# Value and query projection loops: one-trip-deeper deferral of the per-head transposes and score products, with the convolution output alternating between two scratch tags

A Trainium2 kernel in Tile, reviewed for correctness before it was run.

## The reference

~~~python
import math
import jax, jax.numpy as jnp
from jax import lax
import numpy as np
D_MODEL = 1024
BATCH = 1
SEQ = 512
DEPTH = 1
N_META = 16
GDN_HEADS = 8
GDN_DK = 128
GDN_DV = 128
CONV_WIDTH = 4
CHUNK = 64
ATT_HEADS = 8
ATT_KV_HEADS = 2
ATT_HD = 128
ATT_GROUP = ATT_HEADS // ATT_KV_HEADS
IDX_HEADS = 8
IDX_HD = 64
TOPK_MAX = 256
Q_BLOCK = 128
ROPE_THETA = 10000.0
D_FF = 4 * D_MODEL
EPS = 1e-6
GDN_QK_W = GDN_HEADS * GDN_DK
GDN_V_W = GDN_HEADS * GDN_DV
ATT_Q_W = ATT_HEADS * ATT_HD
ATT_KV_W = ATT_KV_HEADS * ATT_HD
SPLITS = (GDN_QK_W, GDN_QK_W, GDN_V_W, GDN_V_W, GDN_HEADS, GDN_HEADS,
          ATT_Q_W, ATT_KV_W, ATT_KV_W, IDX_HEADS * IDX_HD, IDX_HD, IDX_HEADS,
          D_MODEL, D_MODEL)
N_IN = sum(SPLITS)
kernel_name = "hybrid_gdn_dsa_gated_block"
def _rmsnorm(x, g):
    xf = x.astype(jnp.float32)
    y = xf * lax.rsqrt(jnp.mean(xf * xf, axis=-1, keepdims=True) + EPS)
    return (y * g.astype(jnp.float32)).astype(x.dtype)
def _l2norm(x):
    return x * lax.rsqrt(jnp.sum(x * x, axis=-1, keepdims=True) + EPS)
def _rope_tables(pos, dim):
    inv = ROPE_THETA ** (-jnp.arange(0, dim, 2, dtype=jnp.float32) / dim)
    ang = pos.astype(jnp.float32)[:, None] * inv[None, :]
    return jnp.cos(ang), jnp.sin(ang)
def _apply_rope(x, cos, sin):
    half = x.shape[-1] // 2
    xf = x.astype(jnp.float32)
    x1, x2 = xf[..., :half], xf[..., half:]
    c = cos[None, :, None, :]
    s = sin[None, :, None, :]
    return jnp.concatenate([x1 * c - x2 * s, x2 * c + x1 * s], axis=-1).astype(x.dtype)
def _causal_conv(x, w):
    K = w.shape[0]
    T = x.shape[1]
    xp = jnp.pad(x, ((0, 0), (K - 1, 0), (0, 0)))
    y = xp[:, 0:T] * w[0]
    for j in range(1, K):
        y = y + xp[:, j:j + T] * w[j]
    return y
def _gated_delta_rule(q, k, v, beta, g):
    B_, T_, H, dk = q.shape
    dv = v.shape[-1]
    C = CHUNK
    pad = (-N_META) % C
    tail = (-(T_ + pad)) % C
    def padf(a):
        return jnp.pad(a, [(0, 0), (pad, tail)] + [(0, 0)] * (a.ndim - 2))
    q, k, v, beta, g = padf(q), padf(k), padf(v), padf(beta), padf(g)
    N = (T_ + pad + tail) // C
    def vec_chunks(a):
        return a.reshape(B_, N, C, H, a.shape[-1]).transpose(0, 3, 1, 2, 4)
    def sc_chunks(a):
        return a.reshape(B_, N, C, H).transpose(0, 3, 1, 2)
    q, k, v = vec_chunks(q), vec_chunks(k), vec_chunks(v)
    beta, g = sc_chunks(beta), sc_chunks(g)
    gc = jnp.cumsum(g, axis=-1)
    tri_incl = jnp.tril(jnp.ones((C, C), dtype=bool))
    tri_strict = jnp.tril(jnp.ones((C, C), dtype=bool), -1)
    decay = jnp.exp(jnp.where(tri_incl, gc[..., :, None] - gc[..., None, :], -jnp.inf))
    kb = k * beta[..., None]
    A = jnp.where(tri_strict, jnp.einsum('bhncd,bhnsd->bhncs', kb, k) * decay, 0.0)
    eye = jnp.eye(C, dtype=jnp.float32)
    Tm = lax.linalg.triangular_solve(A + eye, jnp.broadcast_to(eye, A.shape),
                                     left_side=True, lower=True, unit_diagonal=True)
    u = jnp.einsum('bhncs,bhnse->bhnce', Tm, v * beta[..., None])
    w = jnp.einsum('bhncs,bhnsd->bhncd', Tm, kb * jnp.exp(gc)[..., None])
    attn = jnp.einsum('bhncd,bhnsd->bhncs', q, k) * decay
    q_dec = q * jnp.exp(gc)[..., None]
    k_tail = k * jnp.exp(gc[..., -1:] - gc)[..., None]
    g_last = jnp.exp(gc[..., -1])
    def to_scan(a):
        return jnp.moveaxis(a, 2, 0)
    xs = (to_scan(q_dec), to_scan(attn), to_scan(u), to_scan(w), to_scan(k_tail), to_scan(g_last))
    def step(S, inp):
        qe, at, u_i, w_i, kt, gl = inp
        v_new = u_i - jnp.einsum('bhcd,bhde->bhce', w_i, S)
        o = jnp.einsum('bhcd,bhde->bhce', qe, S) + jnp.einsum('bhcs,bhse->bhce', at, v_new)
        S = S * gl[..., None, None] + jnp.einsum('bhcd,bhce->bhde', kt, v_new)
        return S, o
    S0 = jnp.zeros((B_, H, dk, dv), jnp.float32)
    _, o = lax.scan(step, S0, xs)
    o = o.transpose(1, 0, 3, 2, 4).reshape(B_, N * C, H, dv)
    return o[:, pad:pad + T_]
def _gdn_branch(q, k, v, z, b_raw, a_raw, conv_w, a_log, dt_bias, norm_w):
    B_, T_, _ = q.shape
    dt = q.dtype
    qkv = jax.nn.silu(_causal_conv(jnp.concatenate([q, k, v], axis=-1), conv_w))
    q, k, v = jnp.split(qkv, [GDN_QK_W, 2 * GDN_QK_W], axis=-1)
    q = q.reshape(B_, T_, GDN_HEADS, GDN_DK).astype(jnp.float32)
    k = k.reshape(B_, T_, GDN_HEADS, GDN_DK).astype(jnp.float32)
    v = v.reshape(B_, T_, GDN_HEADS, GDN_DV).astype(jnp.float32)
    q = _l2norm(q) * (GDN_DK ** -0.5)
    k = _l2norm(k)
    beta = jax.nn.sigmoid(b_raw.astype(jnp.float32))
    g = -jnp.exp(a_log.astype(jnp.float32)) * jax.nn.softplus(a_raw.astype(jnp.float32) + dt_bias.astype(jnp.float32))
    o = _gated_delta_rule(q, k, v, beta, g)
    zf = z.reshape(B_, T_, GDN_HEADS, GDN_DV).astype(jnp.float32)
    o = _rmsnorm(o, norm_w) * jax.nn.silu(zf)
    return o.reshape(B_, T_, GDN_V_W).astype(dt)
def _dsa_branch(q, k, v, qi, ki, wi, rope_att, rope_idx, n_visible):
    B_, T_, _ = q.shape
    cos_a, sin_a = rope_att
    cos_i, sin_i = rope_idx
    q = _apply_rope(q.reshape(B_, T_, ATT_HEADS, ATT_HD), cos_a, sin_a)
    k = _apply_rope(k.reshape(B_, T_, ATT_KV_HEADS, ATT_HD), cos_a, sin_a)
    v = v.reshape(B_, T_, ATT_KV_HEADS, ATT_HD)
    qi = _apply_rope(qi.reshape(B_, T_, IDX_HEADS, IDX_HD), cos_i, sin_i)
    ki = _apply_rope(ki.reshape(B_, T_, 1, IDX_HD), cos_i, sin_i)[:, :, 0]
    wi = wi * ((IDX_HEADS * IDX_HD) ** -0.5)
    kv = jnp.concatenate([k, v], axis=-1)
    topk = min(TOPK_MAX, n_visible // 4)
    nb = -(-T_ // Q_BLOCK)
    Tq = nb * Q_BLOCK
    def to_blocks(a):
        a = jnp.pad(a, [(0, 0), (0, Tq - T_)] + [(0, 0)] * (a.ndim - 2))
        return jnp.moveaxis(a.reshape((B_, nb, Q_BLOCK) + a.shape[2:]), 1, 0)
    key_pos = jnp.arange(T_, dtype=jnp.int32)
    def block(args):
        qb, qib, wib, posb = args
        s = jnp.einsum('bqhd,bsd->bqhs', qib, ki)
        s = jnp.einsum('bqhs,bqh->bqs', jax.nn.relu(s), wib).astype(jnp.float32)
        s = jnp.where(key_pos[None, None, :] <= posb[None, :, None], s, -jnp.inf)
        _, idx = lax.top_k(s, topk)
        kv_sel = jax.vmap(lambda a, i: a[i])(kv, idx)
        k_sel, v_sel = jnp.split(kv_sel, 2, axis=-1)
        qg = qb.reshape(B_, Q_BLOCK, ATT_KV_HEADS, ATT_GROUP, ATT_HD)
        logits = jnp.einsum('bqgrd,bqkgd->bqgrk', qg, k_sel).astype(jnp.float32) * (ATT_HD ** -0.5)
        valid = (idx <= posb[None, :, None])[:, :, None, None, :]
        p = jax.nn.softmax(jnp.where(valid, logits, -jnp.inf), axis=-1).astype(v.dtype)
        o = jnp.einsum('bqgrk,bqkgd->bqgrd', p, v_sel)
        return o.reshape(B_, Q_BLOCK, ATT_Q_W)
    pos_blocks = jnp.arange(Tq, dtype=jnp.int32).reshape(nb, Q_BLOCK)
    out = lax.map(block, (to_blocks(q), to_blocks(qi), to_blocks(wi), pos_blocks))
    return jnp.moveaxis(out, 0, 1).reshape(B_, Tq, ATT_Q_W)[:, :T_]
def setup_inputs(seed: int = 0) -> dict:
    key = jax.random.key(seed)
    ks = jax.random.split(key, 20)
    f32 = jnp.float32
    def nrm(k, shape, scale):
        return jax.random.normal(k, shape, f32) * scale
    def gain(k, shape):
        return 1.0 + 0.02 * jax.random.normal(k, shape, f32)
    dt = jnp.exp(jax.random.uniform(ks[5], (DEPTH, GDN_HEADS), f32, math.log(1e-3), math.log(1e-1)))
    return {
        "x": jax.random.normal(ks[0], (BATCH, SEQ, D_MODEL), f32),
        "meta_tokens": nrm(ks[1], (N_META, D_MODEL), 1.0),
        "pre_mix_norm": gain(ks[2], (DEPTH, D_MODEL)),
        "w_in": nrm(ks[3], (DEPTH, D_MODEL, N_IN), D_MODEL ** -0.5),
        "conv_w": nrm(ks[4], (DEPTH, CONV_WIDTH, 2 * GDN_QK_W + GDN_V_W), CONV_WIDTH ** -0.5),
        "a_log": jnp.log(jax.random.uniform(ks[6], (DEPTH, GDN_HEADS), f32, 1.0, 16.0)),
        "dt_bias": jnp.log(jnp.expm1(dt)),
        "gdn_norm": gain(ks[7], (DEPTH, GDN_DV)),
        "w_branch_gdn": nrm(ks[8], (DEPTH, GDN_V_W, D_MODEL), GDN_V_W ** -0.5),
        "w_branch_dsa": nrm(ks[9], (DEPTH, ATT_Q_W, D_MODEL), ATT_Q_W ** -0.5),
        "w_out": nrm(ks[10], (DEPTH, D_MODEL, D_MODEL), D_MODEL ** -0.5),
        "post_mix_norm": gain(ks[11], (DEPTH, D_MODEL)),
        "pre_mlp_norm": gain(ks[12], (DEPTH, D_MODEL)),
        "w_up": nrm(ks[13], (DEPTH, D_MODEL, D_FF), D_MODEL ** -0.5),
        "w_down": nrm(ks[14], (DEPTH, D_FF, D_MODEL), D_FF ** -0.5),
        "post_mlp_norm": gain(ks[15], (DEPTH, D_MODEL)),
    }
def reference(x, meta_tokens, pre_mix_norm, w_in, conv_w, a_log, dt_bias, gdn_norm,
              w_branch_gdn, w_branch_dsa, w_out, post_mix_norm, pre_mlp_norm, w_up, w_down,
              post_mlp_norm):
    B_, L, _ = x.shape
    meta = jnp.broadcast_to(meta_tokens.astype(x.dtype)[None], (B_, N_META, D_MODEL))
    h = jnp.concatenate([meta, x], axis=1)
    T_ = h.shape[1]
    pos = jnp.arange(T_, dtype=jnp.int32)
    rope_att = _rope_tables(pos, ATT_HD)
    rope_idx = _rope_tables(pos, IDX_HD)
    split_at = [int(i) for i in np.cumsum(SPLITS)[:-1]]
    for l in range(DEPTH):
        n = _rmsnorm(h, pre_mix_norm[l])
        proj = jnp.einsum('btd,dn->btn', n, w_in[l])
        (gq, gk, gv, gz, gb, ga, aq, ak, av, iq, ik, iw, gate_a, gate_b) = jnp.split(proj, split_at, axis=-1)
        y_gdn = _gdn_branch(gq, gk, gv, gz, gb, ga, conv_w[l], a_log[l], dt_bias[l], gdn_norm[l])
        y_dsa = _dsa_branch(aq, ak, av, iq, ik, iw, rope_att, rope_idx, L)
        merged = (jax.nn.sigmoid(gate_a) * jnp.einsum('btv,vd->btd', y_gdn, w_branch_gdn[l])
                  + jax.nn.sigmoid(gate_b) * jnp.einsum('btv,vd->btd', y_dsa, w_branch_dsa[l]))
        mix = jnp.einsum('btd,de->bte', merged, w_out[l])
        h = h + _rmsnorm(mix, post_mix_norm[l])
        n2 = _rmsnorm(h, pre_mlp_norm[l])
        u = jnp.square(jax.nn.relu(jnp.einsum('btd,df->btf', n2, w_up[l])))
        h = h + _rmsnorm(jnp.einsum('btf,fd->btd', u, w_down[l]), post_mlp_norm[l])
    return h[:, N_META:]
_drawn_inputs = setup_inputs
def setup_inputs(seed=0):
    import zlib
    import numpy as np
    out = dict(_drawn_inputs(seed))
    spreads = {}
    factors = {'gdn_norm': 3.797, 'post_mix_norm': 3.79, 'pre_mlp_norm': 13.824, 'post_mlp_norm': 17.705}
    for name, (base, spread) in spreads.items():
        noise = np.random.default_rng([zlib.crc32(name.encode()), seed]).standard_normal(out[name].shape)
        drawn = base * np.exp(spread * noise) if base else spread * noise
        out[name] = __import__('jax').numpy.asarray(drawn.astype(out[name].dtype))
    for name, factor in factors.items():
        out[name] = (out[name] * factor).astype(out[name].dtype)
    return out
~~~

## The kernel before

This version passed the check below.

Parts that the change does not touch are left out, as marked.

~~~python
import math
from contextlib import ExitStack
import numpy as np
import concourse.bass as bass
import concourse.tile as tile
from concourse import mybir
from concourse._compat import with_exitstack
F32 = mybir.dt.float32
F32R = mybir.dt.float32r
I32 = mybir.dt.int32
AF = mybir.ActivationFunctionType
ALU = mybir.AluOpType
AX = mybir.AxisListType
PSUM = bass.MemoryType.PSUM
DRAM = bass.MemoryType.DRAM
P = 128
D = 1024
KT = D // P
NM = 16
L = 512
T = NM + L
HT = T // 2
NH = 8
NT = L // P
DFF = 4096
EPS = 1e-6
BIG = 1e30
TOPK = 128
IDX_H = 8
IDX_D = 64
S4 = {"a": 4 * T, "b": 4 * L}
@with_exitstack
def hybrid_block(ctx: ExitStack, tc: tile.TileContext, io: dict):
    nc = tc.nc
    V, S, G, TE = nc.vector, nc.scalar, nc.gpsimd, nc.tensor
    def pool(name, bufs=1, stack=ctx, **kw):
        return stack.enter_context(tc.tile_pool(name=name, bufs=bufs, **kw))
# ... lines 38 to 49 left out
    def ptile(name, p=None):
        return (p or pp).tile([P, 512], F32, tag="ps", name=name)
    def stile(name):
        return ptile(name, sp)
    def const(name, shape, dt=F32, tag=None):
        return cst.tile(shape, dt, tag=tag or name, name=name)
# ... lines 56 to 58 left out
    tri1 = wk.tile([P, 2, P], F32, tag="tb", name="tri1", bufs=2)
# ... lines 60 to 73 left out
    def wload(src, n, name, room=None):
        raw = wp.tile([P, 1024], F32, tag="raw", name=f"raw_{name}", bufs=2)
        nc.sync.dma_start(raw[:, :n], src)
        if room is None:
            room = [wp.tile([P, 1024], F32R, tag="hl", name=f"{x}_{name}", bufs=5) for x in ("hi", "lo")]
        hi, lo = room
        S.copy(hi[:, :n], raw[:, :n])
        V.tensor_tensor(lo[:, :n], raw[:, :n], f(hi[:, :n]), ALU.subtract)
        return hi, lo
    def rsqrt(out, a, shape, tag):
        p, n = shape
        y, t, h = (wk.tile([P, 40], F32, tag=f"rs_{x}", name=f"{x}_{tag}")[:p, :n] for x in "yth")
# ... lines 86 to 99 left out
    nhi = npool.tile([P, KT, T], F32R, name="nhi")
    nlo = npool.tile([P, KT, T], F32R, name="nlo")
    rb = const("rb", [P, T])
    sqs = wk.tile([P, T], F32, tag="ca", name="sqs", bufs=2)
    xr = slots.tile([P, KT, T], F32, tag="s1", name="xr")
    sq = [slots.tile([P, 4096], F32, tag=("s5", "s6")[x], name=f"sq{x}")[:, : 4 * T].rearrange("p (k t) -> p k t", t=T) for x in range(2)]
    for k in range(KT):
# ... lines 107 to 111 left out
        if k in (0, 2, 4):
            G.tensor_tensor(sq[k // 4][:, k % 4, :], xr[:, k, :], xr[:, k, :], ALU.mult)
        else:
            S.activation(sq[k // 4][:, k % 4, :], xr[:, k, :], AF.Square)
        if k:
            V.tensor_tensor(sqs, sqs if k > 1 else sq[0][:, 0, :], sq[k // 4][:, k % 4, :], ALU.add)
    def token_scales():
        ssn = stile("ssn")
# ... lines 120 to 128 left out
        def rows():
            pb, pc = stile("pb"), stile("pc")
            for t in range(5):
                c, n = tokcols(t)
                dg = wk.tile([P, P], F32, tag="cb", name=f"dg{t}", bufs=2)
# ... lines 134 to 141 left out
    marks, todo = [], []
    def later(keep=0, part=None):
        while len(todo) > keep:
            if part is None:
# ... lines 146 to 149 left out
    def proj_a(w, name, moving=None, m=P, full=True, first=0):
# ... lines 151 to 153 left out
        n2 = (T - first) // 2
        parts = [(ptile(f"pa_{name}_{i}"), first + i * n2, n2) for i in range(2)] if full else [(ptile(f"pa_{name}"), 0, L)]
        for pt, c, n in parts:
            for k in range(KT):
                ws, ms = slice(k * m, (k + 1) * m), slice(base + c, base + c + n)
# ... lines 159 to 161 left out
                if k == KT - 1:
                    marks.append(mark)
        return parts
    misc = const("misc", [96, T])
    G.memset(misc[64:96, :], 0.0)
# ... lines 167 to 179 left out
    scale_rows()
    def small(name, n=5):
        return const(name, [P, n, NH])
    beta, gg, t1, t2, t3 = (small(x) for x in ("beta", "gg", "t1", "t2", "t3"))
    S.activation(t1, sc[:, :, 0:8], AF.Tanh, scale=0.5)
    V.tensor_scalar(beta, t1, 1.0, 0.5, ALU.add, ALU.mult)
    V.tensor_tensor(gg, sc[:, :, 8:16], dtb.rearrange("p (o h) -> p o h", o=1).to_broadcast([P, 5, NH]), ALU.add)
    negabs(t1, gg)
    S.activation(t1, t1, AF.Exp)
    V.tensor_scalar(t2, t1, 2.0, None, ALU.add)
    V.reciprocal(t2, t2)
    V.tensor_tensor(t1, t1, t2, ALU.mult)
    V.tensor_tensor(t2, t1, t1, ALU.mult)
    V.tensor_scalar(t3, t2, 1.0 / 17, None, ALU.mult)
    for d in (15, 13, 11, 9, 7, 5, 3):
        V.scalar_tensor_tensor(t3, t3, 1.0 / d, t2, ALU.add, ALU.mult)
    V.scalar_tensor_tensor(t3, t3, 1.0, t1, ALU.add, ALU.mult)
    V.tensor_scalar(gg, gg, 0.0, None, ALU.max)
    V.scalar_tensor_tensor(gg, t3, 2.0, gg, ALU.mult, ALU.add)
    ea = const("ea", [P, NH])
    S.activation(ea, alog, AF.Exp)
    V.scalar_tensor_tensor(gg, gg, -1.0, ea.rearrange("p (o h) -> p o h", o=1).to_broadcast([P, 5, NH]), ALU.mult, ALU.mult)
    gcp = stile("gcp")
    g4 = gg[:, 1:5, :].rearrange("p a b -> p (a b)")
    TE.matmul(gcp[:, 8:40], tri, g4, start=True, stop=True)
    TE.matmul(gcp[:NM, 0:8], tri[:NM, :NM], gg[:NM, 0, :], start=True, stop=True)
    TE.matmul(gcp[:, 48:80], ones, g4, start=True, stop=True)
    TE.matmul(gcp[:NM, 40:48], ones[:NM, :NM], gg[:NM, 0, :], start=True, stop=True)
    gc, gl = small("gc"), small("gl")
    for dst, o in ((gc, 0), (gl, 40)):
        G.memset(dst[:, 0, :], 0.0)
        V.tensor_copy(dst[:, 1:5, :], gcp[:, o + 8 : o + 40])
        V.tensor_copy(dst[:NM, 0, :], gcp[:NM, o : o + 8])
    egc, egl, kts = small("egc"), small("egl"), small("kts")
    S.activation(egc, gc, AF.Exp)
    S.activation(egl, gl, AF.Exp)
    V.tensor_tensor(kts, gl, gc, ALU.subtract)
    last_exp = S.activation(kts, kts, AF.Exp)
    gtp = stile("gtp")
    TE.transpose(gtp[:32, 0:P], gc[:, 1:5, :].rearrange("p a b -> p (a b)"), ident)
    TE.transpose(gtp[:NH, P : P + NM], gc[:NM, 0, :], ident[:NM, :NM])
    gts = wk.tile([32, P + NM], F32, tag="cb", name="gts", bufs=2)
    V.tensor_copy(gts[:, 0:P], gtp[:32, 0:P])
    V.tensor_copy(gts[:NH, P : P + NM], gtp[:NH, P : P + NM])
    gcd = dr.tile([32, P], F32, name="gcd")
    gcdm = dr.tile([NH, NM], F32, name="gcdm")
    G.dma_start(gcd, gts[:, 0:P])
    G.dma_start(gcdm, gts[:NH, P : P + NM])
    E = slots.tile([P, 32, P], F32, tag="s2", name="E")
    for h in range(NH):
        G.dma_start(E[:, 4 * h : 4 * h + 4, :], gcd.rearrange("(o j h) c -> h o j c", o=1, h=NH)[h].broadcast_to([P, NT, P]))
    zsp = cst.tile([P, 1024], F32, tag="st", name="zsp", bufs=2)[:NM]
    Em, Lmm = (zsp[:, o : o + P].rearrange("p (h s) -> p h s", s=NM) for o in (768, 896))
    G.dma_start(Em, gcdm.rearrange("(o a) b -> o a b", o=1).broadcast_to([NM, NH, NM]))
    V.tensor_tensor(Em, Em, gc[:NM, 0, :].rearrange("p (h o) -> p h o", o=1).to_broadcast([NM, NH, NM]), ALU.subtract)
    negabs(Em, Em)
    def decay_abs(h):
        e = E[:, 4 * h : 4 * h + 4, :]
        V.tensor_tensor(e, e, gc[:, 1:5, h : h + 1].to_broadcast([P, NT, P]), ALU.subtract)
        negabs(e, e)
    silu = []
    def conv(g, c0, parts_of, out, name, wide=False):
        if wide:
            both = wk.tile([P, 2, T], F32, tag="tb", name=f"cb_{name}", bufs=2)
            cv, y = both[:, 0, :], both[:, 1, : T - c0]
        else:
            cv = wk.tile([P, T], F32, tag="cv", name=f"cv_{name}", bufs=2)
            y = wk.tile([P, T], F32, tag="y", name=f"cy_{name}", bufs=2)[:, : T - c0]
        for pt, c, n in parts_of:
            S.copy(cv[:, c : c + n], pt[:, :n])
        f0 = parts_of[0][1]
        V.tensor_tensor(cv[:, f0:], cv[:, f0:], rb[:, f0:], ALU.mult)
        S.activation(y, cv[:, c0:], AF.Copy, scale=convw[:, g, 3:4])
        for s in range(1, 4):
            o = max(c0, s)
            V.scalar_tensor_tensor(y[:, o - c0 :], cv[:, o - s : T - s], convw[:, g, 3 - s : 4 - s], y[:, o - c0 :], ALU.mult, ALU.add)
        with tc.issue_after(last_exp.ins):
            silu.append(S.activation(y if out is None else out, y, AF.Silu))
        return y
    kT = slots.tile([P, NH, T], F32, tag="s1", name="kT")
    ssk = const("ssk", [P, 2, 5, 4])
    G.memset(ssk[:, :, 0, :], 1.0)
    rk = const("rk", [P, 2, 5, 4])
    a1, a2, a3 = (small(x) for x in ("a1", "a2", "a3"))
    LD = 4 * (32 * P + 32)
    ld = [dr.tile([16, LD], F32, name=f"ld{x}") for x in range(2)]
    lam = slots.tile([P, 4096], F32, tag="s6", name="lam")
    lhs = slots.tile([P, 32, P], F32, tag="s3", name="lhs")
    lt = lam[:, 0:1024].rearrange("p (r s) -> p r s", s=32)
    XL = lam[:, 1024:3072].rearrange("p (i c) -> p i c", c=64)
    L1 = lam[:, 3072:4096].rearrange("p (i c) -> p i c", c=32)
    def keys(h):
        w = wload(io["w_k"][h], 1024, f"k{h}")
        parts = proj_a(w, f"k{h}")
        later(1, 0)
        sq = conv(8 + h, 0, parts, kT[:, h, :], f"k{h}", wide=h % 4 > 1)
        S.activation(sq, kT[:, h, :], AF.Square)
        todo.append(lambda: key_norms(h, sq))
    def key_norms(h, sq):
        ps = stile(f"kss{h}")
        for t in range(5):
            c, n = tokcols(t)
            TE.matmul(ps[:n, t : t + 1], sq[:, c : c + n], one, start=True, stop=True)
        x = h // 4
        S.copy(ssk[:, x, 1:5, h % 4], ps[:, 1:5])
        S.copy(ssk[:NM, x, 0, h % 4 : h % 4 + 1], ps[:NM, 0:1])
    def products(x):
        nonlocal last_exp
        h0 = 4 * x
        if x == 0:
            with tc.issue_after(silu[-1].ins):
                for h in range(NH):
                    e = E[:, 4 * h : 4 * h + 4, :]
                    last_exp = S.activation(e, e, AF.Exp)
                last_exp = S.activation(Em, Em, AF.Exp)
        hh = slice(h0, h0 + 4)
        V.tensor_scalar(ssk[:, x], ssk[:, x], EPS, None, ALU.add)
        rsqrt(rk[:, x].rearrange("p a b -> p (a b)"), ssk[:, x].rearrange("p a b -> p (a b)"), (P, 20), f"k{x}")
        V.tensor_tensor(a2[:, :, hh], rk[:, x], beta[:, :, hh], ALU.mult)
        V.tensor_tensor(a1[:, :, hh], a2[:, :, hh], rk[:, x], ALU.mult)
        V.scalar_tensor_tensor(a3[:, :, hh], a1[:, :, hh], -1.0, egc[:, :, hh], ALU.mult, ALU.mult)
        for h in range(h0, h0 + 4):
            gp = stile(f"gp{h}")
            for j in range(NT):
                kt = kT[:, h, NM + j * P : NM + (j + 1) * P]
                TE.matmul(gp[:, j * P : (j + 1) * P], kt, kt, start=True, stop=True)
            for j in range(NT):
                V.scalar_tensor_tensor(lhs[:, 4 * h + j, :], gp[:, j * P : (j + 1) * P], a1[:, 1 + j, h : h + 1], E[:, 4 * h + j, :], ALU.mult, ALU.mult)
        ii = slice(16 * x, 16 * x + 16)
# ... lines 309 to 313 left out
                G.tensor_copy(L1[r2, ii, :], lhs[r2, ii, r1])
            G.tensor_copy(XL[64:128, ii, :], lhs[64:128, ii, 0:64])
    for h in range(NH):
        keys(h)
        if h > 3:
            decay_abs(2 * h - 8)
            decay_abs(2 * h - 7)
    products(0)
    def products_lead():
        gpm = stile("gpm")
        for h in range(NH):
            TE.matmul(gpm[:NM, h * NM : (h + 1) * NM], kT[:, h, 0:NM], kT[:, h, 0:NM], start=True, stop=True)
        for h in range(NH):
            V.scalar_tensor_tensor(Lmm[:, h, :], gpm[:NM, h * NM : (h + 1) * NM], a1[:NM, 0, h : h + 1], Em[:, h, :], ALU.mult, ALU.mult)
    xd = dr.tile([32, 4, 32, 32], F32, name="xd")
    yd = dr.tile([32, 4, 32, 32], F32, name="yd")
    lm_ = dr.tile([NH, NM, NM], F32, name="lm_")
    ym_ = dr.tile([NH, NM, NM], F32, name="ym_")
    def substitute(nlane, n, lt, x, tmp):
        G.memset(x, 0.0)
        G.memset(x.rearrange("p a b -> p (a b)")[:, 0 : n * n : n + 1], 1.0)
        for s in range(n - 1):
            a, b = n - 1 - s, s + 1
            tv = tmp[:, : a * b].rearrange("p (a b) -> p a b", b=b)
            V.tensor_tensor(tv, lt[:, s + 1 :, s : s + 1].to_broadcast([nlane, a, b]), x[:, s : s + 1, :b].to_broadcast([nlane, a, b]), ALU.mult)
            V.tensor_tensor(x[:, s + 1 :, :b], x[:, s + 1 :, :b], tv, ALU.subtract)
            yield
        V.tensor_copy(tmp.rearrange("p (a b) -> p a b", b=n), x.rearrange("p a b -> p b a"))
    Ym = const("Ym", [NM, NH, NM])
    Y = [slots.tile([P, S4[x]], F32, tag=f"s4{x}", name=f"Y{x}")[:, :2048].rearrange("p (i c) -> p i c", c=P) for x in "ab"]
    def inverse():
        lx, ltmp = (wk.tile([P, 1024], F32, tag="tb", name=f"sub{x}", bufs=2) for x in range(2))
        xl = lx.rearrange("p (a b) -> p a b", b=32)
        for x in range(2):
            G.memset(Y[x], 0.0)
        G.memset(XL[0:32, :, 32:64], 0.0)
        yield from substitute(P, 32, lt, xl, ltmp)
        G.dma_start(yd.rearrange("i b r s -> (i b) (r s)"), ltmp)
        G.dma_start(xd.rearrange("i b r s -> (i b) (r s)"), lx)
        for b in (2, 0, 1, 3):
            r = slice(32 * b, 32 * b + 32)
            for x in range(2):
                G.dma_start(Y[x][r, :, r], yd[16 * x : 16 * x + 16, b].rearrange("i s c -> s i c"))
            if b < 3:
                G.dma_start((XL[r, :, r] if b < 2 else L1[r]), xd[:, b].rearrange("i r s -> r i s"))
        yield
        zl, zx = (zsp[:NH, o : o + 256].rearrange("p (a b) -> p a b", b=NM) for o in (0, 256))
        G.dma_start(zl, lm_)
        zt = zsp[:NH, 512:768]
        yield from substitute(NH, NM, zl, zx, zt)
        G.dma_start(ym_.rearrange("h s c -> h (s c)"), zt)
        G.dma_start(Ym, ym_.rearrange("h s c -> s h c"))
    inv = inverse()
    def advance(n):
        for _ in range(n):
            next(inv, None)
    vb = slots.tile([P, 32, P], F32, tag="s5", name="vb")
    vbm = cst.tile([NM, NH, P], F32, tag="st", name="vbm", bufs=2)
    for h in range(NH):
        w = wload(io["w_v"][h], 1024, f"v{h}")
        parts = proj_a(w, f"v{h}")
        later(1, 1)
        vT = conv(16 + h, 0, parts, None, f"v{h}")
        if h == 1:
            products(1)
            products_lead()
            G.dma_start(lm_.rearrange("h r s -> r h s"), Lmm)
            G.affine_select(E, E, pattern=[[0, 32], [1, P]], compare_op=ALU.is_ge, fill=0.0, base=0, channel_multiplier=-1)
        advance(3 if h > 3 else 0)
        def value_rows(h=h, vT=vT):
            ps, pm = stile(f"vtp{h}"), stile(f"vtm{h}")
            for j in range(NT):
                TE.transpose(ps[:, j * P : (j + 1) * P], vT[:, NM + j * P : NM + (j + 1) * P], ident)
            TE.transpose(pm[:NM, 0:P], vT[:, 0:NM], ident)
            for j in range(NT):
                S.mul(vb[:, 4 * h + j, :], ps[:, j * P : (j + 1) * P], a2[:, 1 + j, h : h + 1])
            S.mul(vbm[:, h, :], pm[:NM, 0:P], a2[:NM, 0, h : h + 1])
        todo.append(value_rows)
    qT = slots.tile([P, NH, L], F32, tag="s3", name="qT")
    ssq = const("ssq", [P, NT, NH])
    for h in range(NH):
        w = wload(io["w_q"][h], 1024, f"q{h}")
        q = qT[:, h, :]
        parts = proj_a(w, f"q{h}", first=NM - 4)
        later(1, 1)
        sq = conv(h, NM, parts, q, f"q{h}")
        S.activation(sq, q, AF.Square)
        def scores(h=h, q=q, sq=sq):
            ps = stile(f"qss{h}")
            for j in range(NT):
                TE.matmul(ps[:, j : j + 1], sq[:, j * P : (j + 1) * P], one, start=True, stop=True)
            S.copy(ssq[:, :, h], ps[:, 0:NT])
            pa = stile(f"qk{h}")
            for j in range(NT):
                c = j * P
                TE.matmul(pa[:, c : c + P], kT[:, h, NM + c : NM + c + P], q[:, c : c + P], start=True, stop=True)
            e = E[:, 4 * h : 4 * h + 4, :]
            V.tensor_tensor(e, pa.rearrange("p (j c) -> p j c", c=P), e, ALU.mult)
        todo.append(scores)
        advance(5)
    later()
    rq, rqq = small("rq", NT), small("rqq", NT)
    advance(60)
    V.tensor_scalar(ssq, ssq, EPS, None, ALU.add)
    rsqrt(rq.rearrange("p a b -> p (a b)"), ssq.rearrange("p a b -> p (a b)"), (P, 32), "q")
    V.tensor_scalar(rq, rq, float(P) ** -0.5, None, ALU.mult)
    V.scalar_tensor_tensor(rqq, rq, 1.0 / P, rq, ALU.mult, ALU.mult)
    def rows_part(pt, pairs, lhs, t, cs, first=True, last=True):
        for i, (c, (hi, lo)) in enumerate(pairs):
            for kk in range(2):
                lh, ll = lhs(2 * c + kk, t)
                whi, wlo = (a.rearrange("p (k d) -> p k d", k=2)[:, kk, cs] for a in (hi, lo))
                beg, end = first and i + kk == 0, last and i == len(pairs) - 1 and kk == 1
                TE.matmul(pt, lh, whi, start=beg, stop=False)
                TE.matmul(pt, lh, wlo, start=False, stop=False)
                TE.matmul(pt, ll, whi, start=False, stop=end)
    def proj_half(src, name, lhs, evac, chunks=4, room=lambda: None, order=range(NT)):
        pts = [stile(f"{name}{t}") for t in range(4)]
        for c in range(chunks):
            w = wload(src[c], 1024, f"{name}{c}", room())
            for t in order:
                rows_part(pts[t], [(c, w)], lhs, t, slice(0, 512), c == 0, c == chunks - 1)
        for t in order:
            evac(pts[t], t)
    def proj_rows(src, name, lhs, evac, done, more, room):
        proj_half(src[0], f"{name}a", lhs, lambda pt, t: evac(pt, t, 0, 512, 0))
        ws = [(c, wload(src[1, c], 1024, f"{name}b{c}", room[c])) for c in range(4)]
        for t in range(NT):
            pt = ptile(f"{name}b{t}")
            rows_part(pt, ws, lhs, t, slice(0, 512))
            evac(pt, t, 512, 512, 1)
            done(t, 2)
            if t:
                more(t - 1)
        more(NT - 1)
    gnh = const("gnh", [P, P])
    G.dma_start(gnh, io["gdn_norm"].broadcast_to([P, P]))
    zn = slots.tile([P, NT, D], F32, tag="s6", name="zn")
    def z_products():
        for hf in range(4):
            ws = [wload(io["w_z"][hf, c], 1024, f"z{hf}{c}") for c in range(2)]
            for t in range(NT):
                pt = ptile(f"pb_z{hf}{t}")[:, :256]
                ts = slice(NM + t * P, NM + (t + 1) * P)
                for k in range(KT):
                    whi, wlo = (a[:, (k % 4) * 256 : (k % 4) * 256 + 256] for a in ws[k // 4])
                    TE.matmul(pt, nhi[:, k, ts], whi, start=(k == 0), stop=False)
# ... lines 461 to 464 left out
                zg = wk.tile([P, T], F32, tag=("y", "cv")[t % 2], name=f"zg{hf}{t}", bufs=2)[:, :256]
# ... lines 466 to 480 left out
    Mt = wk.tile([P, 1024], F32, tag="tb", name="Mt", bufs=2)
# ... lines 482 to 504 left out
    for qd in range(4):
        pm, py = stile(f"pm2{qd}"), stile(f"py2{qd}")
        M2 = wk.tile([64, 512], F32, tag="tb", name=f"M2{qd}", bufs=2)
# ... lines 508 to 519 left out
    def ktok(cols, n, col, h0, name):
# ... lines 521 to 523 left out
        kt = wk.tile([P, 512], F32, tag="cc", name=f"kt{name}", bufs=2)[:n].rearrange("p (a b) -> p a b", b=P)
# ... lines 525 to 528 left out
    def recurrence():
        st = cst.tile([P, NH, P], F32, tag="st", name="st_m", bufs=2)
        grp = (0, 4)
        kt = [ktok(slice(0, NM), NM, 0, h0, f"m{h0}") for h0 in grp]
        for a, h0 in enumerate(grp):
# ... lines 534 to 536 left out
            wsb = wk.tile([P, 512], F32, tag="cb", name=f"wm{h0}", bufs=2)[:NM]
# ... lines 538 to 541 left out
        for j in range(NT):
            last = j == NT - 1
            c = slice(NM + j * P, NM + (j + 1) * P)
            st2 = None if last else cst.tile([P, NH, P], F32, tag="st", name=f"st_{j}", bufs=2)
            sso = wk.tile([P, NH], F32, tag="sso", name=f"sso{j}", bufs=2)
            osb = wk.tile([P, NH, P], F32, tag="tb", name=f"osb{j}", bufs=2)
# ... lines 548 to 552 left out
            for h0 in grp:
                R[h0] = wk.tile([P, 512], F32, tag="ca", name=f"R{j}{h0}", bufs=2)
# ... lines 555 to 557 left out
            for h0 in grp:
# ... lines 559 to 561 left out
                wsb[h0] = wk.tile([P, 512], F32, tag="cb", name=f"w{j}{h0}", bufs=2)
# ... lines 563 to 578 left out
            for h0 in grp:
# ... lines 580 to 583 left out
                V.tensor_tensor(o, po, o, ALU.add)
                sq = R[h0]
                S.activation(sq, o, AF.Square)
                V.tensor_reduce(sso[:, h0 : h0 + 4], sq.rearrange("p (a b) -> p a b", b=P), AX.X, ALU.add)
            st = st2
            V.tensor_tensor(sso, sso, rqq[:, j, :], ALU.mult)
            V.tensor_scalar(sso, sso, EPS, None, ALU.add)
            ro = wk.tile([P, NH], F32, tag="ro", name=f"ro{j}", bufs=2)
# ... lines 592 to 601 left out
    def rope_tables(name):
        tb = wk.tile([P, 2, T], F32, tag="tb", name=f"tb_{name}", bufs=2)
# ... lines 604 to 607 left out
    def rope(parts, tb, half, base, out, name, np_=P):
        for pt, c, n in parts:
            u = wk.tile([P, T], F32, tag="y", name=f"ru_{name}{c}", bufs=2)
# ... lines 611 to 619 left out
    ik = cst.tile([P, 2, T], F32R, tag="st", name="ik", bufs=2)
    ikr = wk.tile([P, T], F32, tag="cv", name="ikr", bufs=2)
# ... lines 622 to 626 left out
    iq = slots.tile([P, 8, L], F32R, tag="s1", name="iq")
    def index_queries(m):
        w = wload(io["w_iq"][m], 1024, f"iq{m}")
        r = wk.tile([P, T], F32, tag="cv", name=f"iqr{m}", bufs=2)[:, :L]
# ... lines 631 to 639 left out
    ak = slots.tile([P, S4["a"]], F32R, tag="s4a", name="ak").rearrange("p (x g t) -> p x g t", x=2, g=2)
    mask = slots.tile([P, S4["b"]], F32, tag="s4b", name="mask")[:, : sum(nks)]
    def index_scores(i):
        nk = nks[i]
        parts = [(0, nk)] if nk <= 512 else [(0, nk // 2), (nk // 2, nk // 2)]
        acc = mask[:, offs[i] : offs[i] + nk]
        for h in range(IDX_H):
            qs = slice(i * P, (i + 1) * P)
            r = wk.tile([P, T], F32, tag="ca", name=f"ir{i}{h}", bufs=2)[:, :nk]
            for o, n in parts:
                ps = stile(f"is{i}{h}{o}")
                TE.matmul(ps[:, :n], iq[:, h, qs], ik[:, 0, o : o + n], start=True, stop=False)
# ... lines 652 to 664 left out
    yhi = slots.tile([P, NH, L], F32R, tag="s3", name="yhi")
    ylo = slots.tile([P, NH, L], F32R, tag="s2", name="ylo")
    mg = slots.tile([P, KT, L], F32, tag="s5", name="mg")
# ... lines 668 to 683 left out
    av = [cst.tile([P, 5, 256], F32R, tag="st", name=f"av{x}", bufs=2) for x in range(2)]
    V.memset(misc, 0.0)
    S.copy(av[0][0:96, 4, :], misc[:, 0:256])
    for g in range(2):
        w = wload(io["w_ak"][g], 1024, f"ak{g}")
        r = wk.tile([P, T], F32, tag="cv", name=f"akr{g}", bufs=2)
        rope(proj_a(w, f"ak{g}"), tba, 64, 0, r, f"ak{g}")
        split(ak[:, 0, g, :], ak[:, 1, g, :], r)
    for g in range(2):
        w = wload(io["w_av"][g], 1024, f"av{g}")
        vT = wk.tile([P, T], F32, tag="cv", name=f"avT{g}", bufs=2)
        for pt, c, n in proj_a(w, f"av{g}"):
            V.tensor_tensor(vT[:, c : c + n], pt[:, :n], rb[:, c : c + n], ALU.mult)
        ps, pm = stile(f"avp{g}"), stile(f"avm{g}")
        for t in range(4):
            TE.transpose(ps[:, t * P : (t + 1) * P], vT[:, NM + t * P : NM + (t + 1) * P], ident)
        TE.transpose(pm[:NM, 0:P], vT[:, 0:NM], ident)
        gs = slice(g * P, (g + 1) * P)
        split(av[0][:, 0:4, gs], av[1][:, 0:4, gs], ps.rearrange("p (a b) -> p a b", b=P))
# ... lines 703 to 706 left out
    def queries(g, r_):
        if r_ == 0:
            aq.append(slots.tile([P, 2, 4, L], F32R, tag=("s6", "s3")[g], name=f"aq{g}"))
        w = wload(io["w_aq"][4 * g + r_], 1024, f"aq{g}{r_}")
        query_done(g, r_, proj_a(w, f"aq{g}{r_}", full=False))
    def query_done(g, r_, parts):
        a = aq[g]
        r = wk.tile([P, T], F32, tag="cv", name=f"aqr{g}{r_}", bufs=2)[:, :L]
        rope(parts, tba, 64, NM, r, f"aq{g}{r_}")
        split(a[:, 0, r_, :], a[:, 1, r_, :], r)
    for r_ in range(4):
        queries(0, r_)
    for i in range(NT):
        nk = nks[i]
        mk = mask[:, offs[i] : offs[i] + nk]
        m8 = wk.tile([P, 8], F32, tag="m8", name=f"m8{i}", bufs=2)
        if i == 0:
            rev = wk.tile([P, 512], F32, tag="cc", name="rev", bufs=2)[:, :nk]
# ... lines 725 to 737 left out
    lms = slots.tile([P, 2, 4, T], F32, tag="s1", name="lms")
    scale = float(P) ** -0.5
    pm3 = [wk.tile([P, 512], F32R, tag="cc", name=f"pm3{x}", bufs=2)[0:96, :] for x in range(2)]
    for x in range(2):
        S.copy(pm3[x], misc[:, 0:512])
    sgb = slots.tile([P, KT, L], F32, tag="s2", name="sgb")
    aq.append(slots.tile([P, 2, 4, L], F32R, tag="s3", name="aq1"))
# ... lines 745 to 769 left out
    def softmax(g, i):
        nk = nks[i]
        parts = [(0, nk)] if nk <= 512 else [(0, nk // 2), (nk // 2, nk // 2)]
        qs = slice(i * P, (i + 1) * P)
        a = aq[g]
        lm = lms[:, i % 2, :, :nk]
        mx = wk.tile([P, 3, 4], F32, tag="mx", name=f"mx{i}{g}", bufs=2)
        for r_ in range(4):
            with after_piece():
                init = -3.0e38
                for pi, (o, n) in enumerate(parts):
                    ps = stile(f"as{i}{g}{r_}{o}")
                    TE.matmul(ps[:, :n], a[:, 0, r_, qs], ak[:, 0, g, o : o + n], start=True, stop=False)
# ... lines 783 to 792 left out
        nm, sm, rs = (wk.tile([P, 4], F32, tag=x, name=f"{x}{i}{g}", bufs=2) for x in ("nm", "sm", "rs"))
        V.tensor_scalar(nm, mx[:, len(parts) - 1, :], -scale, None, ALU.mult)
        for r_ in range(4):
            S.activation(lm[:, r_, :], lm[:, r_, :], AF.Exp, bias=nm[:, r_ : r_ + 1], scale=scale, accum_out=sm[:, r_ : r_ + 1])
# ... lines 797 to 808 left out
    def values(g, i, lm):
# ... lines 810 to 813 left out
        for t in range(i + 2):
# ... lines 815 to 828 left out
            else:
                ph = wk.tile([P, 512], F32R, tag="ca", name=f"ph{i}{g}{t}", bufs=2)
                pl = wk.tile([P, 512], F32R, tag="cb", name=f"pl{i}{g}{t}", bufs=2)
# ... lines 832 to 852 left out
    mhi = slots.tile([P, KT, L], F32R, tag="s1", name="mhi")
    mlo_ = [slots.tile([P, S4[x]], F32R, tag=f"s4{x}", name=f"mlo{x}")[:, :2048].rearrange("p (k t) -> p k t", t=L) for x in "ab"]
    mlo = [mlo_[k // 4][:, k % 4, :] for k in range(KT)]
    for m in range(KT):
# ... lines 857 to 865 left out
        tm = wk.tile([P, T], F32, tag="y", name=f"tm{m}", bufs=2)[:, :L]
# ... lines 867 to 869 left out
    h2 = slots.tile([P, NT, D], F32, tag="s3", name="h2")
    gx = slots.tile([P, 4, D], F32, tag="s5", name="gx")
# ... lines 872 to 877 left out
    xs = slots.tile([P, NT, D], F32, tag="s6", name="xs")
# ... lines 879 to 881 left out
    def rms(out, a, t, sc_, name):
        v = wk.tile([P, 1], F32, tag="rv", name=f"rv_{name}", bufs=2)
# ... lines 884 to 888 left out
    def root(out, v, name):
        y, t, h = (wk.tile([P, 1], F32, tag=f"rt_{x}", name=f"{x}_{name}", bufs=2) for x in "yth")
# ... lines 891 to 895 left out
    def mix_done(t, n):
        r1 = wk.tile([P, 1], F32, tag="r1", name=f"r1{t}", bufs=2)
# ... lines 898 to 902 left out
    bop = {x: mp.tile([P, 2, 4, 256], F32R, name=f"bop{x}") for x in ("B11", "B21", "B22", "T1")}
    F = [cst.tile([P, 1024], F32, tag="st", name=f"F0{x}", bufs=2) for x in range(2)] + [wk.tile([P, 1024], F32, tag="tb", name=f"F1{x}", bufs=2) for x in range(2)]
    def fblock(b, t):
        return F[2 * b + t // 2][:, 512 * (t % 2) : 512 * (t % 2) + 512].rearrange("p (k t) -> p k t", t=P)
    def operand(x, t_, src):
        nonlocal last_n2
        if x == "B12" and x not in bop:
            t = slots.tile([P, 2, 2, 4, 256], F32R, tag="s1", name="b12t2")
# ... lines 911 to 924 left out
    def token_sums():
# ... lines 926 to 935 left out
        t4 = [cst.tile([P, 1024], F32R, tag="st", name=f"t4{x}", bufs=2) for x in range(2)]
# ... lines 937 to 941 left out
    def mlp_scale():
        sm = wk.tile([P, NT], F32, tag="s1", name="s1n", bufs=2)
# ... lines 944 to 949 left out
    def o_evac(pt, t, c0, n, i):
        cs = slice(c0, c0 + n)
        V.tensor_tensor(h2[:, t, cs], pt, gpost[:, cs], ALU.mult)
        jk = wk.tile([P, T], F32, tag="ca", name=f"jk{i}{t}", bufs=2)[:, :n]
# ... lines 954 to 956 left out
    room = quarters_of(slots.tile([P, 4, 1024], F32R, tag="s2", name="oroom"))
    proj_rows(io["w_out"], "o", lambda k, t: (mhi[:, k, t * P : (t + 1) * P], mlo[k][:, t * P : (t + 1) * P]), o_evac, mix_done, mix_more,
              (room[0:2], room[2:4], None, None))
    gfin = [wk.tile([P, 512], F32, tag="cc", name=f"gfin{x}", bufs=2) for x in range(2)]
    for x in range(2):
        G.dma_start(gfin[x], io["post_mlp_norm"][:, 512 * x : 512 * x + 512].broadcast_to([P, 512]))
    acc_ = [slots.tile([P, S4[x]], F32, tag=f"s4{x}", name=f"macc{x}")[:, :2048].rearrange("p (t d) -> p t d", d=D) for x in "ab"]
    acc = [acc_[t // 2][:, t % 2, :] for t in range(NT)]
    ss3 = const("ss3", [P, NT, 4])
    NG = DFF // 512
# ... lines 967 to 969 left out
    def pair(name):
# ... lines 971 to 975 left out
        hi = wp.tile([P, 1024], F32R, tag="hl", name=f"hi_{name}", bufs=5)
        return [hi, side["lo"] if x == 2 and "lo" in side else wp.tile([P, 1024], F32R, tag="hl", name=f"lo_{name}", bufs=5)]
    def up_block(i, k, g):
        return io["w_up"][4 * g + 2 * i : 4 * g + 2 * i + 2, :, 512 * k : 512 * k + 512].rearrange("m p c -> p m c")
    def load(raw, i, k, g):
        nc.sync.dma_start(raw.rearrange("p (m c) -> p m c", m=2), up_block(i, k, g))
    def parts(raw, room):
        split(room[0], room[1], raw)
        return room
    def product(pt, w, b, start):
        b = [x.rearrange("p (k t) -> p k t", t=256) for x in b] if isinstance(b, list) else [b[:, 0], b[:, 1]]
# ... lines 987 to 992 left out
    def copied(pt, tag, name):
        t = wk.tile([P, T], F32, tag=tag, name=name, bufs=2)[:, :L]
        S.copy(t, pt)
        return t
    def hidden(g, i, j, a, b=None):
        u = wk.tile([P, T], F32, tag="y", name=f"u{g}{i}{j}", bufs=2)[:, :L]
# ... lines 999 to 1006 left out
    def up_plain(g):
        early = quarters_of(slots.tile([P, 4, 1024], F32R, tag="s2", name="eroom"))
        ws = [wload(io["w_up"][4 * g + m], 1024, f"up{g}{m}", (early[0:2], early[2:4], None, None)[m]) for m in range(4)]
        us[g] = slots.tile([P, 2, 4, L], F32R, tag="s6", name=f"u{g}")
# ... lines 1011 to 1022 left out
    def up(g):
        nm = f"up{g}"
        if g == 1:
            R = {"21": gx[:, 2, :], "22": gx[:, 3, :]}
            for x in ("11", "12"):
                R[x] = wp.tile([P, 1024], F32, tag="raw", name=f"raw_{nm}{x}", bufs=2)
        else:
            R = {x: side["R"][:, i, :] for i, x in enumerate(("11", "12", "21", "22"))}
        if "S" not in side:
            side["S"] = wk.tile([P, 1024], F32, tag="tb", name="Ssum", bufs=2)
            side["lo"] = wk.tile([P, 1024], F32R, tag="tb", name="lo_side", bufs=2)
# ... lines 1034 to 1036 left out
        X = ptile(f"{nm}X")
        product(X, parts(R["11"], pair(f"{nm}A11")), bop["B11"], True)
        E1 = copied(X, "cb", f"E1{g}")
        us[g] = slots.tile([P, 2, 4, L], F32R, tag="s2", name=f"u{g}")
        V.tensor_tensor(s_, R["21"], R["22"], ALU.add)
        Y = ptile(f"{nm}Y")
        product(Y, parts(s_, pair(f"{nm}S1")), bop["T1"], True)
        E5 = copied(Y, "ca", f"E5{g}")
        V.tensor_tensor(s_, s_, R["11"], ALU.subtract)
        product(X, parts(s_, pair(f"{nm}S2")), bop["T2"], False)
        U = copied(X, "cv", f"U{g}")
        V.tensor_tensor(s_, R["12"], s_, ALU.subtract)
        product(Y, parts(s_, pair(f"{nm}S4")), bop["B22"], False)
        hidden(g, 0, 1, U, Y)
        V.tensor_tensor(R["21"], R["11"], R["21"], ALU.subtract)
        product(X, parts(R["21"], pair(f"{nm}S3")), bop["T3"], False)
        hidden(g, 1, 1, E5, X)
        Z = ptile(f"{nm}Z")
        product(Z, parts(R["12"], pair(f"{nm}A12")), bop["B21"], True)
        hidden(g, 0, 0, E1, Z)
        product(X, parts(R["22"], pair(f"{nm}A22")), bop["T4"], False)
        hidden(g, 1, 0, X)
    def lhs(gs):
# ... lines 1060 to 1062 left out
    def down(gs):
# ... lines 1064 to 1070 left out
        for hf in range(2):
            c0 = 2 * (gs[0] % 2)
            n = 2 * len(gs)
            proj_half(io["w_down"][g // 2][hf][c0 : c0 + n], f"d{g}{hf}", lhs(gs), lambda pt, t: evac(pt, t, hf), n, lambda: pair("d"), (2, 3, 0, 1))
    def down_last(g):
        def d_evac(pt, t, c0, n, i, end):
            a = acc[t][:, c0 : c0 + n]
            V.tensor_tensor(a, a, pt, ALU.add)
            jk = wk.tile([P, T], F32, tag="ca", name=f"jd{i}{t}", bufs=2)[:, :n]
            if end:
                V.tensor_tensor_reduce(out=jk, in0=a, in1=a, scale=1.0, scalar=0.0, op0=ALU.mult, op1=ALU.add, accum_out=ss3[:, t, i : i + 1])
            else:
                S.activation(jk, a, AF.Square, accum_out=ss3[:, t, i : i + 1])
            G.tensor_tensor(a, a, gfin[c0 // 512][:, c0 % 512 : c0 % 512 + n], ALU.mult)
        def out(t, n):
            r3 = wk.tile([P, 1], F32, tag="r1", name=f"r3{t}", bufs=2)
# ... lines 1087 to 1110 left out
    side["pair"] = quarters_of(slots.tile([P, 4, 1024], F32R, tag="s5", name="side_pair"))[0:2]
    turn = 3
    side["R"] = slots.tile([P, 4, 1024], F32, tag="s6", name="R")
# ... lines 1114 to 1121 left out
def layout(x, meta_tokens, pre_mix_norm, w_in, conv_w, a_log, dt_bias, gdn_norm, w_branch_gdn, w_branch_dsa, w_out,
           post_mix_norm, pre_mlp_norm, w_up, w_down, post_mlp_norm):
    def cols(w, c0, n, width=P):
        k = w.shape[0] // P
        a = np.asarray(w)[:, c0 : c0 + n * width].reshape(k, P, n, width)
        return a.transpose(2, 1, 0, 3).reshape(n, P, k * width)
    w = np.asarray(w_in)[0]
# ... lines 1129 to 1144 left out
    def table(dim):
# ... lines 1146 to 1150 left out
        return np.stack([np.tile(np.concatenate([c, c]), (r, 1)), np.tile(np.concatenate([-s, s]), (r, 1))], axis=1).astype(np.float32)
# ... lines 1152 to 1161 left out
OUT = "out"
def kernel(**inputs):
# ... lines 1164 to 1167 left out
    io = {k: nc.dram_tensor(k, a.shape, mybir.dt.from_np(a.dtype), kind="ExternalInput").ap() for k, a in arrays.items()}
    io[OUT] = nc.dram_tensor(OUT, (L, D), F32, kind="ExternalOutput").ap()
# ... lines 1170 to 1174 left out
~~~

## The change

The work that follows each convolution in the value and query loops (the transposes in `value_rows`, the norm and `kT`·q products in `scores`) is held back one head longer. It may also issue after the first half of the current projection rather than the second, so TensorE does not wait for a convolution that is still running on the other engines. Three convolution outputs are then alive at once, so `conv` takes a `room` argument and the heads alternate between tags `y` and `ca`, which have two buffers each. The first two value heads keep the shorter queue so that the last key norms are emitted before `products(1)`.

~~~diff
--- before.py
+++ after.py
@@ -237,15 +237,15 @@
         e = E[:, 4 * h : 4 * h + 4, :]
         V.tensor_tensor(e, e, gc[:, 1:5, h : h + 1].to_broadcast([P, NT, P]), ALU.subtract)
         negabs(e, e)
     silu = []
-    def conv(g, c0, parts_of, out, name, wide=False):
+    def conv(g, c0, parts_of, out, name, wide=False, room="y"):
         if wide:
             both = wk.tile([P, 2, T], F32, tag="tb", name=f"cb_{name}", bufs=2)
             cv, y = both[:, 0, :], both[:, 1, : T - c0]
         else:
             cv = wk.tile([P, T], F32, tag="cv", name=f"cv_{name}", bufs=2)
-            y = wk.tile([P, T], F32, tag="y", name=f"cy_{name}", bufs=2)[:, : T - c0]
+            y = wk.tile([P, T], F32, tag=room, name=f"cy_{name}", bufs=2)[:, : T - c0]
         for pt, c, n in parts_of:
             S.copy(cv[:, c : c + n], pt[:, :n])
         f0 = parts_of[0][1]
         V.tensor_tensor(cv[:, f0:], cv[:, f0:], rb[:, f0:], ALU.mult)
@@ -371,10 +371,10 @@
     vbm = cst.tile([NM, NH, P], F32, tag="st", name="vbm", bufs=2)
     for h in range(NH):
         w = wload(io["w_v"][h], 1024, f"v{h}")
         parts = proj_a(w, f"v{h}")
-        later(1, 1)
-        vT = conv(16 + h, 0, parts, None, f"v{h}")
+        later(1 if h < 2 else 2, 0)
+        vT = conv(16 + h, 0, parts, None, f"v{h}", room=("y", "ca")[h % 2])
         if h == 1:
             products(1)
             products_lead()
             G.dma_start(lm_.rearrange("h r s -> r h s"), Lmm)
@@ -394,10 +394,10 @@
     for h in range(NH):
         w = wload(io["w_q"][h], 1024, f"q{h}")
         q = qT[:, h, :]
         parts = proj_a(w, f"q{h}", first=NM - 4)
-        later(1, 1)
-        sq = conv(h, NM, parts, q, f"q{h}")
+        later(2, 0)
+        sq = conv(h, NM, parts, q, f"q{h}", room=("y", "ca")[h % 2])
         S.activation(sq, q, AF.Square)
         def scores(h=h, q=q, sq=sq):
             ps = stile(f"qss{h}")
             for j in range(NT):
~~~

## The check

The check is the build for the chip, then a run in the instruction-level simulator with its race detector on. The run must end, and the outputs must be finite and agree with the reference within bounds. The ways it can end:

A. it passes
B. a data race: two accesses to the same memory (SBUF, PSUM or DRAM) that nothing orders, a PSUM bank conflict among them
C. a semaphore race: a wait that different increments can meet, or an increment or clear that is not ordered with a wait and can change what the wait sees
D. deadlock or hang: instructions wait on each other for ever, whether the build finds the cycle, the simulator stops, or the run times out
E. NaN or inf turns up in an output or on the way
F. wrong values: finite, but they differ from the reference by more than the check allows
G. a read of memory that was never written or still holds another tile's data, or an access out of bounds
H. the build refuses the kernel: no space, an operand or instruction that the hardware rules do not allow, or a check of the builder such as low-precision accumulation
I. the chip stops the program with an error

## The review, before the run

**Queue contents.** Each `keys(h)` calls `later(1, 0)` and then appends, so the key loop ends with todo = [k6, k7].
- v0 keeps 1, pops k6, and ends with [k7, v0].
- v1 keeps 1 and pops k7. `products(1)` then runs, and it reads `ssk[:, 1]` for heads 4 to 7. All four `key_norms` are emitted by then. Keeping 2 here would have read an unwritten column; `1 if h < 2 else 2` prevents that.
- v2 pops nothing and ends with [v0, v1, v2].
- v3 pops v0, and so on until v7 pops v4 and leaves [v5, v6, v7].
- q0, q1 and q2 pop v5, v6 and v7. q3 to q7 pop q0 to q4. The bare `later()` drains q5 to q7 before `ssq` is used.

**Slots of tag `y` (2).** The order is k4, k5, v0, v2, v4, v6, q0, q2, q4, q6. Each tile needs the one two places earlier to have had its last reader emitted.
- v0 needs k4 (popped in keys(6)), and v2 needs k5 (keys(7)).
- v4 needs v0 (v3), and v6 needs v2 (v5).
- q0 needs v4 (v7), and q2 needs v6 (q1).
- q4 needs q0 (q3), and q6 needs q2 (q5).
- Every release comes before the next first write in program order.

**Slots of tag `ca` (2).** The order is sqs, v1, v3, v5, v7, q1, q3, q5, q7.
- v3 needs `sqs`, which belongs to the token scales completed before the keys.
- v5 needs v1 (v4), and v7 needs v3 (v6).
- q1 needs v5 (q0), q3 needs v7 (q2), q5 needs q1 (q4), and q7 needs q3 (q6).
- The next `ca` users are `R{j}{h0}` in `recurrence`, after the drain.

**Deadlock.** In the value and query loops, all releases and all `issue_after` edges point to earlier instructions. Within them, the earliest unscheduled instruction can therefore always go. Both `proj_a` calls are full, so each trip adds two marks. Part 0 is the form `keys` already used.

**Space.** `sqs` already gave `ca` two slots of [P, T] F32. The new tiles are the same shape, so SBUF does not grow.

**Other tags.**
- `cv` is still used only within a trip.
- The `tb` tiles of k6 and k7 are finished before `sub0` and `sub1` start at v4.
- `vbm` is first written at v3 instead of v2, still after `zsp` and before `st_m` in tag `st`.
- `qT` takes `s3` after `lhs` is last read in `products(1)`.

**Data used late.** `value_rows` reads `a2`, whose heads are written in `products(0)` and `products(1)`, both before v0 is popped. `scores` reads `kT` and `qT` and rewrites `E` in place. Its `E` slice was masked by `affine_select` in v1 and has no other user before the drain. The closures bind `h`, `vT`, `q` and `sq` as defaults, so late execution uses the right head.

**PSUM.** `value_rows` and `scores` each take two `stile` tiles and evacuate both within the call. The Trainium skill's "PSUM" page says two engines in one bank and quadrant at once collide. Tile dependencies order the transposes, matmuls and evacuations on these tiles, and the tile shapes and written regions are unchanged.

**Numerics.** The same instructions run on the same operands, and only position and scratch address change. `y` is fully written by the `AF.Copy` activation before the taps accumulate, so the new slot brings no stale or NaN bytes.

**Least trust.** The v1 to v3 transition, where the queue depth changes while key norms, `products(1)` and the first `ca` tiles meet. The second risk is the unseen body of `later`, if it picks marks differently from how `keys` implies.

A 94%, B 1%, C 0.5%, D 2%, E 0.5%, F 0.5%, G 1%, H 0.5%, I 0%.

Forecast: A

## The result

The version passed the check. It also gave the right result on a Trainium2 chip.

## An earlier try

An earlier version of this change read memory that it had not written, or went out of bounds:

~~~text
RuntimeError: Attempt to read data for sbuf tensor ssk_331 (id: 51) accessed memory that's partially uninitialized
~~~

From that version to this one:

~~~diff
--- before.py
+++ after.py
@@ -366,19 +366,19 @@
     inv = inverse()
     def advance(n):
         for _ in range(n):
             next(inv, None)
     vb = slots.tile([P, 32, P], F32, tag="s5", name="vb")
     vbm = cst.tile([NM, NH, P], F32, tag="st", name="vbm", bufs=2)
     for h in range(NH):
         w = wload(io["w_v"][h], 1024, f"v{h}")
         parts = proj_a(w, f"v{h}")
-        later(2, 0)
+        later(1 if h < 2 else 2, 0)
         vT = conv(16 + h, 0, parts, None, f"v{h}", room=("y", "ca")[h % 2])
         if h == 1:
             products(1)
             products_lead()
             G.dma_start(lm_.rearrange("h r s -> r h s"), Lmm)
             G.affine_select(E, E, pattern=[[0, 32], [1, P]], compare_op=ALU.is_ge, fill=0.0, base=0, channel_multiplier=-1)
         advance(3 if h > 3 else 0)
         def value_rows(h=h, vT=vT):
             ps, pm = stile(f"vtp{h}"), stile(f"vtm{h}")
~~~

## Which parts matter

Each of these was run through the same check:

- the change without its part at lines 247 to 247 (from `y = wk.tile([P, T], F32, tag="y", name=f"cy_{name}", bufs=2)[:, : T - `) of the kernel before: passed the check
- the change without its part at lines 375 to 376 (from `later(1, 1)`) of the kernel before: passed the check

## Why

Delaying the closures is safe only if each one still stands in the code ahead of whatever consumes its results. Slot reuse is the second question, and it proved less strict.

**`ssk` before `products(1)`.** This is the place an earlier try decides. The key loop ends with [k6, k7] queued. Before `products(x)`, `key_norms` alone writes `ssk[:, x, 1:5, h % 4]`; the earlier `G.memset(ssk[:, :, 0, :], 1.0)` covers only the lead column.
- With `later(2, 0)` on every value trip, v0 pops nothing and v1 pops only k6. `products(1)` then runs `V.tensor_scalar(ssk[:, x], ssk[:, x], EPS, None, ALU.add)` with head 7's columns unwritten.
- Tile takes dependencies from code order, so a write emitted later cannot feed that read. The earlier try stopped on `ssk_331` being "partially uninitialized".
- With `later(1 if h < 2 else 2, 0)`, v0 pops k6 and v1 pops k7, both before `products(1)`. That line is the only difference from the earlier try, and this version passed.
- A bound of `h < 1` would leave k7 queued at v1 and bring the same read back (not run).

**Slots of the convolution output.** With `room=("y", "ca")[h % 2]`, each first write finds the tile two places earlier in its tag with its last reader already emitted. For example, v4 reuses v0's `y` slot and v0's rows are emitted at v3. No slot wait points forward in the code. Two runs show that this is not needed for passing here:
- Without line 247, all outputs share `y`. The waiter, v2's first write of `y`, stands before the holder's last reads, v0's rows, which are emitted at v3.
- Without lines 375 to 376, v6 and v7 both hold `y`. The waiter, q0's first write, stands before v6's rows, emitted at q1.

Both passed. The likely reason is in the code. `value_rows` reads an older `vT`, `a2` and its own `stile` tiles, and nothing in it depends on the waiting convolution. The next `proj_a` needs PSUM tiles that `S.copy(cv[:, c : c + n], pt[:, :n])` frees, and that copy writes `cv`, not `y`. The scheduler can therefore run the older head's rows first. The second tag thus looks like a means to avoid waiting, not a condition for a right result; no timing is shown.

**End of the query loop.** `later(2, 0)` leaves q5, q6 and q7 queued after the last trip. The bare `later()` drains them before `V.tensor_scalar(ssq, ssq, EPS, None, ALU.add)`. Without it, three columns of `ssq` would be read unwritten (not run).

**Late closures.** `value_rows(h=h, vT=vT)` and `scores(h=h, q=q, sq=sq)` bind their trip's values, so a longer delay does not change the head they act on. `scores` updates `E` in place, after the `affine_select` of v1 in every case.

**Numerics.** The same operands pass through the same operations. `y` is fully written by the `AF.Copy` activation before any tap accumulates, so the new slot brings nothing stale.

The evidence does not settle how `later` uses its second argument, since its body is left out. No run changed the query loop's queue depth alone.

## On a chip

This version also gave the right result on a Trainium2 chip, so the result itself is not left open. Whether the deeper queue shortens the run is not shown by any measurement here.

## The review in hindsight

The forecast was right. The deciding step was the queue count at the key-to-value boundary: "v1 keeps 1 and pops k7", followed by "Keeping 2 here would have read an unwritten column". The earlier try failed in exactly that way, on `ssk`, and the v1 to v3 transition was also named as the place of least trust.

One statement was too strong. "Each tile needs the one two places earlier to have had its last reader emitted" was presented as a requirement. It is not a necessary condition here: the runs without line 247 and without lines 375 to 376 both break it and both pass. The printed code suggests why that is possible, since `value_rows` of an older head does not depend on the newer head's convolution, and Tile may move other ready work ahead of a write that waits for a slot. The conclusion about deadlock was unaffected.

## What to carry to other kernels

When deferred work is held back longer, list the queue's contents trip by trip, including what the previous loop left in it, and check each consumer outside the queue against the last pop before it. A read emitted before its writer does not wait for it, because dependencies follow code order; it finds unwritten bytes or an older value, and the earlier try failed on unwritten bytes. A tile that waits for a slot whose last reader comes later in the code is not by itself a deadlock: ask whether that reader depends on the waiter, directly or through another slot or an ordering edge. In two runs here it did not, and both passed.
